# A change to a kernel

A Trainium2 kernel in Tile. Each change is traced through the code before it is run; then its result is given, and at the end why.

## The inputs

From the reference program:

~~~python
D_MODEL = 1024
BATCH = 1
SEQ = 128
DEPTH = 2
DEC_BATCH = 1
DEC_SEQ = 512
PAST_LEN = 128
GRID_W = 64
EPS = 1e-6
GATE_FLOOR = 1e-30
GDN_HEADS = 4
GDN_DK = 64
GDN_DV = 64
GDN_CONV = 5
GDN_CHUNK = 64
GDN_QK = GDN_HEADS * GDN_DK
GDN_W = GDN_HEADS * GDN_DV
GDN_CONV_CH = 2 * GDN_QK + GDN_W
HG_HEADS = 4
HG_DK = 64
HG_DV = 64
HG_CHUNK = 64
HG_QK = HG_HEADS * HG_DK
HG_W = HG_HEADS * HG_DV
MLA_HEADS = 4
MLA_Q_RANK = 384
MLA_KV_RANK = 256
MLA_NOPE = 128
MLA_ROPE = 64
MLA_DV = 128
MLA_QK = MLA_NOPE + MLA_ROPE
MLA_W = MLA_HEADS * MLA_DV
ROPE_BASE = 10000.0
Q_BLOCK = 128
MIX_W = GDN_W + HG_W + MLA_W
IN_SIZES = (GDN_QK, GDN_QK, GDN_W, GDN_W, 2 * GDN_HEADS, 2 * GDN_HEADS,
            HG_QK, HG_W, 2 * HG_QK, HG_W,
            MLA_Q_RANK, MLA_KV_RANK, MLA_ROPE)
IN_DIM = sum(IN_SIZES)
D_FF = -(-8 * D_MODEL // (3 * 256)) * 256
kernel_name = 'hybrid_gdn_hgrn2_mla_diffusion_step'
F32 = jnp.float32
~~~

The reference program's inputs, by name, type and shape:

~~~text
x_prompt: float32 [1, 128, 1024]
x_sample: float32 [1, 512, 1024]
cache_mla_ckv: float32 [1, 2, 128, 256]
cache_mla_krope: float32 [1, 2, 128, 64]
state_gdn: float32 [1, 2, 2, 4, 64, 64]
state_hgrn: float32 [1, 2, 2, 4, 64, 64]
c: float32 [1, 1024]
c_ctx: float32 [1024]
w_ada: float32 [2, 1024, 6144]
b_ada: float32 [2, 6144]
g_pre_mix: float32 [2, 1024]
g_post_mix: float32 [2, 1024]
g_pre_ffn: float32 [2, 1024]
g_post_ffn: float32 [2, 1024]
w_in: float32 [2, 1024, 3024]
w_out: float32 [2, 1024, 1024]
gdn_conv_w: float32 [2, 768, 5]
gdn_a_log: float32 [2, 2, 4]
gdn_dt_bias: float32 [2, 2, 4]
gdn_norm_w: float32 [2, 64]
hgrn_lb: float32 [2, 256]
hgrn_norm_w: float32 [2, 64]
mla_q_norm_w: float32 [2, 384]
mla_w_uq: float32 [2, 384, 768]
mla_kv_norm_w: float32 [2, 256]
mla_w_ukv: float32 [2, 256, 1024]
w_ffn_in: float32 [2, 1024, 5632]
w_ffn_out: float32 [2, 2816, 1024]
~~~

## The kernel

This version passes the check below. Parts that the changes do not touch are left out, as marked.

~~~python
import math
from contextlib import ExitStack
import numpy as np
import concourse.bass as bass
import concourse.tile as tile
from concourse import mybir
F32 = mybir.dt.float32
F32R = mybir.dt.float32r
U32 = mybir.dt.uint32
AF = mybir.ActivationFunctionType
ALU = mybir.AluOpType
AX = mybir.AxisListType
L = 2
D = 1024
KD = 8
TS, TP, TC = 512, 128, 128
NT = TS + TP
HALF = NT // 2
NC = NT // 64
NCS = TS // 64
NFF = 22
EPS = 1e-6
FLOOR = 1e-30
HALVES = ((0, HALF), (HALF, NT), (HALF, TS), (TS, NT))
SEGS = (((0, HALF, 0),), ((HALF, TS, 0), (TS, NT, 1)), ((HALF, TS, 0),), ((TS, NT, 1),))
BASE = (0, HALF, HALF, HALF)
WHOLE = tuple(enumerate(HALVES[:2]))
def local(piece):
    a, b = HALVES[piece]
    return slice(a - BASE[piece], b - BASE[piece])
QSCALE = 192 ** -0.5
HP = (slice(0, 64), slice(64, 128))
BUFS = {"h": 8, "r": 12, "w0": 7, "w1": 7}
NRAW = 3
WK = 4
WPRI = 20000
GPRI = 8000
ORDER = "g0 g1 i0|2*e0 i1+L0|2*m0+e1 P0|f0 a0|m1+f1"
ALAG, BLAG = 3, 1
NSP, NFILL, NPACE = 6, 8, 8
AD0, AD1 = 7, 7
SPRI = 5000
NKEEP = 6
GR = (1, 2), (1, 2)
MPRI = 8000
HPRI = 0
KPRI = 0
CPRI = 8000
T_Q, T_K, T_V, T_Z = 0, 1, 2, 3
W_AB = 8
FIRST = ((W_AB, ("g0", "g1")), (T_Z, ("g0", "g1")))
W_HG = 9
W_CQ = 19
W_CKV = 22
N_WIN = 24
V_GPM, V_GOM, V_GPF, V_GOF, V_BADA = 0, 8, 16, 24, 32
V_CONV, V_GNW, V_HNW, V_QNW, V_KNW = 80, 110, 111, 112, 115
V_ALOG, V_DT = 117, 121
NVEC = 125
C_ID, C_OBD, C_L, C_U, C_GM, C_LU = 0, 128, 256, 512, 640, 1024
C_SEL, C_PERM, C_DUP = 1152, 1168, 1296
NCST = 1552
def shape_constants():
# ... lines 64 to 67 left out
    c[:, C_ID:C_ID + 128] = np.eye(128)
    c[:, C_OBD:C_OBD + 128] = same
    c[:, C_L:C_L + 128] = same & (t[:, None] > t[None, :])
    c[:, C_L + 128:C_L + 256] = same & (t[:, None] < t[None, :])
    i = np.arange(64)
    c[:, C_U:C_U + 64] = t[:, None] <= i[None, :]
    c[:, C_U + 64:C_U + 128] = t[:, None] >= i[None, :]
    r, q = t[:, None], i[None, :]
    c[:, C_GM:C_GM + 64] = r == q
    for n, b in enumerate((2, 4, 8, 16, 32)):
        blk = (r // (2 * b)) == (q // (2 * b))
        lo = blk & ((r // b) % 2 == 1) & ((q // b) % 2 == 0)
# ... lines 80 to 96 left out
def rope_tables():
    rows = TS // 64
    row = np.repeat(np.arange(rows, dtype=np.float32), 64)
    col = np.tile(np.arange(64, dtype=np.float32), rows)
# ... lines 101 to 106 left out
    st = sn[:, f // 32, f % 16].T * np.where((f // 16) % 2 == 0, -1.0, 1.0)[:, None]
# ... lines 108 to 111 left out
def gview(arr, g):
    return arr[:, g, 0:NCS] if g < 2 else arr[:, :, NCS:NC]
def pview(t, g):
    if g < 2:
        return t.rearrange("p (c t) -> p c t", t=64)
    return t[:, 0:256].rearrange("p (d c t) -> p d c t", d=2, t=64)
def flat3(ap):
    return ap.rearrange("p c t -> p (c t)")
def all_mask(m):
    return m.unsqueeze(2).to_broadcast([128, 2, NC, 64])
def all_scal(s):
    return s.unsqueeze(3).to_broadcast([128, 2, NC, 64])
def units(g):
    if g < 2:
        return [(g, c, c * 64) for c in range(NCS)]
    return [(d, NCS + c, (d * 2 + c) * 64) for d in range(2) for c in range(NC - NCS)]
def two(ap, i0, i1):
    st = i1 - i0
    if st > 0:
        return ap[:, i0:i1 + 1:st]
    return ap[:, i0:(i1 - 1 if i1 > 0 else None):st]
class Builder:
    def __init__(self, ctx, tc, I, O, dbg=None):
        self.tc, self.nc, self.I, self.O = tc, tc.nc, I, O
        self.dbg = dbg
        mk = lambda n, **k: ctx.enter_context(tc.tile_pool(name=n, bufs=1, **k))
        self.cp = mk("const")
        self.rp = mk("region")
        self.wp = mk("weights")
        self.sp = mk("small")
        self.pp = mk("psum", space=bass.MemoryType.PSUM)
        self.dp = mk("dram", space=bass.MemoryType.DRAM)
# ... lines 144 to 146 left out
    def nm(self, s):
        self.uid += 1
        return f"{s}_{self.uid}"
    def blk(self, shape, dt=F32, tag=None):
        tag = tag or self.btag
        return self.rp.tile(list(shape), dt, tag=tag, name=self.nm(tag), bufs=BUFS[tag])
    def use(self, ptag, btag):
        self.ptag, self.btag = ptag, btag
    def small(self, tag, shape, bufs=1, dt=F32):
        return self.sp.tile(shape, dt, tag=tag, name=self.nm(tag), bufs=bufs)
    def ps(self, shape=(128, 512), tag=None):
        tag = tag or self.ptag
        if tag == "g":
            self.alt = 1 - getattr(self, "alt", 0)
            tag = f"g{self.alt}"
        return self.pp.tile(list(shape), F32, tag=tag, name=self.nm("m"), bufs=2)
    def tap(self, name, ap):
        if self.dbg is not None:
            self.dbg(self.nc, name, ap)
    def setup(self):
        nc, I = self.nc, self.I
        nc.scalar.preload_act_table_set("natural_log_exp_and_others")
        ct = self.small("ct", [128, KD, 2])
        nc.sync.dma_start(out=ct, in_=I["cT"])
        self.cst = self.cp.tile([128, NCST], F32, name="cst")
        nc.sync.dma_start(out=self.cst[:, 0:C_OBD], in_=I["cst"][:, 0:C_OBD])
        self.vec = self.cp.tile([128, L, NVEC], F32, name="vec")
        nc.sync.dma_start(out=self.vec, in_=I["vecs"])
        c = self.cst
        self.ident = c[:, C_ID:C_ID + 128]
        self.obd = c[:, C_OBD:C_OBD + 128]
        self.Lm = c[:, C_L:C_L + 256].rearrange("p (d j) -> p d j", d=2)
        self.U = c[:, C_U:C_U + 128].rearrange("p (d j) -> p d j", d=2)
        self.GM = c[:, C_GM:C_GM + 384].rearrange("p (b j) -> p b j", b=6)
        self.lo16, self.up16 = c[:, C_LU:C_LU + 64], c[:, C_LU + 64:C_LU + 128]
        self.sel = c[:, C_SEL:C_SEL + 16].rearrange("p (h j) -> p h j", h=2)
        self.perm = c[:, C_PERM:C_PERM + 128]
        self.dup = c[:, C_DUP:C_DUP + 256].rearrange("p (r j) -> p r j", r=2)
        self.onesD = self.cp.tile([128, 128], F32, name="onesD")
        nc.vector.memset(self.onesD, 1.0 / D)
        self.epst = self.cp.tile([128, 1], F32, name="epst")
        nc.vector.memset(self.epst, EPS)
        self.onet = self.cp.tile([128, 1], F32, name="onet")
        nc.vector.memset(self.onet, 1.0)
        self.drP = [self.dp.tile([8, 2 * NC, 16, 16], F32, name=f"drP{i}") for i in range(2)]
        self.drT = [self.dp.tile([8, 2 * NC, 16, 16], F32, name=f"drT{i}") for i in range(2)]
        self.xd = [self.dp.tile([128, KD, NT], F32, name=f"xd{i}") for i in range(3)]
        self.mods, self.mod = {}, {}
        e = self.small("ce", [128, KD, 2])
        nc.scalar.activation(e, ct, AF.Exp, scale=-1.0)
        nc.vector.tensor_scalar_add(e, e, 1.0)
        nc.vector.reciprocal(e, e)
        self.sc = self.cp.tile([128, KD, 32], F32, name="silu_c")
        nc.vector.memset(self.sc, 0.0)
        nc.vector.tensor_tensor(out=self.sc[:, :, 0:2], in0=ct, in1=e, op=ALU.mult)
        lb = self.small("lbe", [128, L, 2])
        nc.sync.dma_start(out=lb, in_=I["lb"])
        mxl = self.small("lbm", [128, 2])
        nc.vector.tensor_tensor(out=mxl, in0=lb[:, 0], in1=lb[:, 1], op=ALU.max)
        for l in range(L):
            nc.vector.tensor_tensor(out=lb[:, l], in0=lb[:, l], in1=mxl, op=ALU.subtract)
        nc.scalar.activation(lb, lb, AF.Exp)
        sm = self.small("lbs", [128, 2])
        nc.vector.tensor_tensor(out=sm, in0=lb[:, 0], in1=lb[:, 1], op=ALU.add)
        nc.vector.reciprocal(sm, sm)
        self.lb = self.cp.tile([128, L, 2], F32, name="lbounds")
        self.lb1 = self.cp.tile([128, L, 2], F32, name="lbounds1")
        g = self.small("lbg", [128, L, 2])
        for l in range(L):
            nc.vector.tensor_tensor(out=g[:, l], in0=lb[:, l], in1=sm, op=ALU.mult)
# ... lines 217 to 220 left out
    def ada(self, l, groups, tag, btag, depth):
# ... lines 222 to 224 left out
        if l not in self.mods:
            self.mods[l] = self.small("mods", [128, 48, 2], bufs=2)
        mods = self.mods[l]
        for ng in groups:
# ... lines 229 to 239 left out
            unit += 1
            nc.scalar.activation(row, acc, AF.Copy)
            tp = self.ps(tag=tag)
            for b in range(4):
# ... lines 244 to 249 left out
                                        in1=bv.unsqueeze(2).to_broadcast([128, 4, 2]), op=ALU.add)
            self.ada_end(l, ng)
    def start(self, xs, tag, btag, depth):
        nc, I = self.nc, self.I
        ring = [self.blk([128, 2, 512], tag=btag) for _ in range(depth)]
        unit = 0
        bada = self.vec[:, 0, V_BADA:V_BADA + 16].rearrange("p (q f b) -> p q f b", q=2, f=2)
        gpm = self.vec[:, 0, V_GPM:V_GPM + 8].rearrange("p (f b) -> p f b", f=2)
        h = [(self.wide("h", F32R), self.wide("h", F32R)) for _ in range(2)]
        for f in range(2):
            acc = self.ps((64, 512), tag)
            for k in range(KD):
                for q in range(2):
                    raw = ring[unit // 2 % depth][:, unit % 2]
                    unit += 1
                    nc.sync.dma_start(out=raw, in_=I["w_ada"][0, 0, k, f + 2 * q])
                    nc.tensor.matmul(acc[32 * q:32 * q + 32, :], lhsT=self.sc[:, k, :], rhs=raw,
                                     start=(k == 0), stop=(k == KD - 1), tile_position=(0, 32 * q))
            row = self.small("row", [64, 512], bufs=1)
            nc.scalar.activation(row, acc, AF.Copy)
            tp = self.ps((128, 4, 2, 32), tag)
            for b in range(4):
                nc.tensor.transpose(tp[:, b].rearrange("p q r -> p (q r)"), row[:, b * 128:(b + 1) * 128], self.ident[0:64, 0:64])
            md = self.small("md", [128, 2, 4, 2], bufs=2)
            for q in range(2):
                nc.vector.tensor_tensor(out=md[:, q], in0=tp[:, :, q, 0:2],
                                        in1=bada[:, q, f].unsqueeze(2).to_broadcast([128, 4, 2]), op=ALU.add)
            G = self.small("mg", [128, 4, 2], bufs=2)
            nc.vector.tensor_scalar_add(G, md[:, 1], 1.0)
            nc.vector.tensor_tensor(out=G, in0=G, in1=gpm[:, f].unsqueeze(2).to_broadcast([128, 4, 2]), op=ALU.mult)
            for s in range(2):
                self.modulate(xs[s], h[s], G, md[:, 0], s, f * 4)
        nc.sync.dma_start(out=self.cst[:, C_OBD:], in_=I["cst"][:, C_OBD:])
        return h
    def ada_end(self, l, ng):
        nc = self.nc
        mods = self.mods[l]
        def gv(off):
            return self.vec[:, l, off:off + 8].unsqueeze(2).to_broadcast([128, 8, 2])
        def gain(nme, sc, off):
            t = self.small(nme, [128, 8, 2], bufs=2)
            nc.vector.tensor_scalar_add(t, sc, 1.0)
            nc.vector.tensor_tensor(out=t, in0=t, in1=gv(off), op=ALU.mult)
            return t
        def gate(nme, gt, off):
            t = self.small(nme, [128, 8, 2], bufs=2)
            nc.vector.tensor_tensor(out=t, in0=gt, in1=gv(off), op=ALU.mult)
            return t
        m = self.mod.setdefault(l, {})
        if ng == 0:
            m["sh1"] = mods[:, 0:8]
            m["G1"] = gain("G1", mods[:, 8:16], V_GPM)
        if ng == 1:
            m["sh2"] = mods[:, 24:32]
            m["P1"] = gate("P1", mods[:, 16:24], V_GOM)
        if ng == 2:
            m["G2"] = gain("G2", mods[:, 32:40], V_GPF)
            m["P2"] = gate("P2", mods[:, 40:48], V_GOF)
    def after(self, inst, earlier):
        dep = mybir.DependencyInfo(mybir.DependencyClass.NoSync, mybir.DependencyReason.DATA)
        self.tc.add_manual_dep(inst.ins, earlier.ins.name, dep, reason="activation table order")
    def rstd_from(self, dst, src, scale=1.0):
        nc = self.nc
        ln = nc.scalar.activation(dst, src, AF.Ln, bias=self.epst, scale=scale)
        if self.table is not None:
            self.after(ln, self.table)
            self.table = None
        nc.scalar.activation(dst, dst, AF.Exp, scale=-0.5)
    def stat(self, btag):
        return self.blk([128, 4, HALF], tag=btag)
    def stat_add(self, st, src, k, sl=slice(0, HALF)):
        nc = self.nc
        t = st[:, 1 + k % 2, sl] if k else st[:, 0, sl]
        nc.scalar.activation(t, src, AF.Square)
        if k:
            nc.vector.tensor_tensor(out=st[:, 0, sl], in0=st[:, 0, sl], in1=t, op=ALU.add)
    def stat_end(self, st, tag, sl=slice(0, HALF)):
        ps = self.ps((128, sl.stop - sl.start), tag)
        self.nc.tensor.matmul(ps, lhsT=self.onesD, rhs=st[:, 0, sl], start=True, stop=True)
        rs = st[:, 3, sl]
        self.rstd_from(rs, ps)
        return rs
    def wide(self, btag, dt=F32):
        ts = [self.blk([128, 4, HALF], dt, btag) for _ in range(2)]
        return lambda k: ts[k // 4][:, k % 4]
    def x_load(self, src, half, btag):
        a, b = HALVES[half]
        ts = [self.blk([128, 4, HALF], tag=btag) for _ in range(2)]
        for g in range(2):
            self.nc.sync.dma_start(out=ts[g], in_=src[:, 4 * g:4 * g + 4, a:b])
        return ts, (lambda k: ts[k // 4][:, k % 4])
    def x_store(self, dst, half, ts):
        a, b = HALVES[half]
        for g in range(2):
            self.nc.sync.dma_start(out=dst[:, 4 * g:4 * g + 4, a:b], in_=ts[g])
    def unit(self, x, half, tag, btag):
        st = self.stat(btag)
        for k in range(KD):
            self.stat_add(st, x(k), k)
        rs = self.stat_end(st, tag)
        for k in range(KD):
            self.nc.vector.tensor_tensor(out=x(k), in0=x(k), in1=rs, op=ALU.mult)
    def modulate(self, x, h, G, sh, half, k0):
        nc = self.nc
        h0 = HALVES[half][0]
        for i in range(4):
            xk, hk, lk = x(k0 + i), h[0](k0 + i), h[1](k0 + i)
            for (a, b, s) in SEGS[half]:
                v, hi = xk[:, a - h0:b - h0], hk[:, a - h0:b - h0]
                nc.scalar.activation(hi, v, AF.Identity, bias=sh[:, i, s:s + 1], scale=G[:, i, s:s + 1])
                nc.vector.tensor_scalar(out=v, in0=v, scalar1=G[:, i, s:s + 1], scalar2=sh[:, i, s:s + 1], op0=ALU.mult, op1=ALU.add)
            nc.vector.tensor_tensor(out=lk, in0=xk, in1=hk.bitcast(F32), op=ALU.subtract)
    def norm_mod(self, x, st, G, sh, half, tag):
# ... lines 363 to 366 left out
        for k in range(KD):
            u = self.small("u", [128, HALF], bufs=2)
            for (a, b, s) in SEGS[half]:
                a, b = a - h0, b - h0
# ... lines 371 to 379 left out
    def post_norm(self, x, y, st, P, piece, tag, nxt=None):
        nc = self.nc
        sl = local(piece)
        rs = self.stat_end(st, tag, sl)
        for k in range(KD):
            for (a, b, s) in SEGS[piece]:
                v = y(k)[:, a - BASE[piece]:b - BASE[piece]]
                nc.vector.scalar_tensor_tensor(out=v, in0=v, scalar=P[:, k, s:s + 1], in1=st[:, 3, a - BASE[piece]:b - BASE[piece]],
                                               op0=ALU.mult, op1=ALU.mult)
            nc.vector.tensor_tensor(out=x(k)[:, sl], in0=x(k)[:, sl], in1=y(k)[:, sl], op=ALU.add)
            if nxt is not None:
                self.stat_add(nxt, x(k), k)
    def split(self, hi, lo, src):
        self.nc.scalar.activation(hi, src, AF.Copy)
        self.nc.vector.tensor_tensor(out=lo, in0=src, in1=hi.bitcast(F32), op=ALU.subtract)
    def weights(self, dram, nk, keep=None, again=False):
        nc = self.nc
        with self.tc.high_priority(offset=WPRI):
            raw = self.wp.tile([128, WK * 128], F32, tag="raw", name=self.nm("raw"), bufs=NRAW)
            wh = self.wp.tile([128, WK, 128], F32R, tag="wh", name=self.nm("wh"), bufs=2)
            wl = keep if keep is not None else self.wp.tile([128, WK, 128], F32R, tag="wl", name=self.nm("wl"), bufs=2)
            r3 = raw.rearrange("p (k n) -> p k n", n=128)
            nc.sync.dma_start(out=r3[:, :nk], in_=dram)
            if again:
                nc.scalar.activation(wh[:, :nk], r3[:, :nk], AF.Copy)
            else:
                self.split(wh[:, :nk], wl[:, :nk], r3[:, :nk])
        return wh, wl
    def gemm_acc(self, ps, dram, rhs, nk, k0, keep=None, again=False):
        n = min(WK, nk - k0)
        wh, wl = self.weights(dram[:, k0:k0 + n], n, None if keep is None else keep[:, k0:k0 + n], again)
        for k in range(n):
            kk = k0 + k
            for i, (w, e) in enumerate(((wh, 0), (wh, 1), (wl, 0))):
                for h in ps:
                    self.nc.tensor.matmul(ps[h], lhsT=w[:, k], rhs=rhs(e, kk, h),
                                          start=(kk == 0 and i == 0), stop=(kk == nk - 1 and i == 2))
    def gemm_ps(self, halves, tags=("g0", "g1")):
        return {h: self.pp.tile([128, HALVES[h][1] - HALVES[h][0]], F32, tag=tags[h % 2], name=self.nm("g"), bufs=2) for h in halves}
    def gemm(self, dram, rhs, nk, halves=(0, 1), keep=None, again=False):
        ps = self.gemm_ps(halves)
        for k0 in range(0, nk, WK):
            self.gemm_acc(ps, dram, rhs, nk, k0, keep, again)
        return ps
    def out(self, ps, dst):
        for h, p in ps.items():
            a, b = HALVES[h]
            self.nc.scalar.activation(dst[:, a:b], p, AF.Copy)
    def log_sigmoid(self, dst, src, t):
        nc = self.nc
        nc.scalar.activation(t, src, AF.Abs)
        nc.scalar.activation(t, t, AF.Exp, scale=-1.0)
        nc.scalar.activation(t, t, AF.Ln, bias=self.onet)
        nc.vector.scalar_tensor_tensor(out=dst, in0=src, scalar=0.0, in1=t, op0=ALU.min, op1=ALU.subtract)
    def gates(self, l, ps):
        nc = self.nc
        mkab = self.mkab
        for h, (a, b) in WHOLE:
            nc.scalar.activation(mkab[0:80, a:b], ps[h][0:80], AF.Copy)
        ab = self.ps((128, NC, 8))
        for c in range(NC):
            for hp in range(2):
                nc.tensor.matmul(ab[hp * 64:hp * 64 + 64, c], lhsT=mkab[64:80, c * 64:c * 64 + 64],
                                 rhs=self.sel[64:80, hp], start=True, stop=True)
        abv = ab.rearrange("p c (y n) -> p y n c", y=2)
        def bc(ap):
            return ap.unsqueeze(2).to_broadcast([128, 4, NC])
        xa = self.small("ga_x", [128, 2, 4, NC])
        nc.vector.tensor_tensor(out=xa[:, 0], in0=abv[:, 0], in1=bc(self.vec[:, l, V_DT:V_DT + 4]), op=ALU.add)
        nc.vector.tensor_scalar_mul(xa[:, 1], abv[:, 1], -1.0)
        t = self.small("ga_t", [128, 2, 4, NC])
        nc.scalar.activation(t, xa, AF.Abs)
        nc.scalar.activation(t, t, AF.Exp, scale=-1.0)
        nc.scalar.activation(t, t, AF.Ln, bias=self.onet)
        nc.vector.scalar_tensor_tensor(out=t, in0=xa, scalar=0.0, in1=t, op0=ALU.max, op1=ALU.add)
        beta = self.small("beta", [128, 4, NC])
        nc.scalar.activation(beta, t[:, 1], AF.Exp, scale=-1.0)
        na = self.small("ga_n", [128, 4])
        nc.scalar.activation(na, self.vec[:, l, V_ALOG:V_ALOG + 4], AF.Exp)
        nc.vector.tensor_scalar_mul(na, na, -1.0)
        g = self.small("gates", [128, 4, NC])
        nc.vector.tensor_tensor(out=g, in0=t[:, 0], in1=bc(na), op=ALU.mult)
        cg = self.ps((128, 3, 4, NC))
        for d in range(2):
            for pr in range(2):
                u = pr * 2 + d
                nc.tensor.matmul(cg[:, 0, u], lhsT=self.Lm[:, d], rhs=g[:, u], start=True, stop=True)
                nc.tensor.matmul(cg[:, 2, u], lhsT=self.Lm[:, 1 - d], rhs=g[:, u], start=True, stop=True)
        nc.tensor.matmul(cg[:, 1].rearrange("p n c -> p (n c)"), lhsT=self.obd, rhs=g.rearrange("p n c -> p (n c)"),
                         start=True, stop=True)
        eg = self.small("eg", [128, 3, 4, NC])
        nc.vector.tensor_tensor(out=eg[:, 2], in0=cg[:, 2], in1=g, op=ALU.add)
        nc.scalar.activation(eg[:, 0:2], cg[:, 0:2], AF.Exp)
        nc.scalar.activation(eg[:, 2], eg[:, 2], AF.Exp)
        nc.vector.tensor_scalar_mul(eg[:, 2], eg[:, 2], -1.0)
        nc.vector.tensor_tensor(out=eg[:, 0], in0=eg[:, 0], in1=beta, op=ALU.mult)
        self.g, self.beta, self.btail, self.egl, self.ngc = g, beta, eg[:, 0], eg[:, 1], eg[:, 2]
        self.tap(f"g{l}", g)
        self.tap(f"beta{l}", beta)
    def conv(self, l, ps, j, cb, acc):
        nc = self.nc
        for a in (0, TS + 2, NT + 4):
            nc.gpsimd.memset(cb[:, a:a + 2], 0.0)
        nc.scalar.activation(cb[:, 2:2 + HALF], ps[0], AF.Copy)
        nc.scalar.activation(cb[:, 2 + HALF:2 + TS], ps[1][:, 0:TS - HALF], AF.Copy)
        nc.scalar.activation(cb[:, 4 + TS:4 + NT], ps[1][:, TS - HALF:HALF], AF.Copy)
        w = lambda i: self.vec[:, l, V_CONV + j * 5 + i:V_CONV + j * 5 + i + 1]
        nc.vector.tensor_scalar_mul(acc, cb[:, 0:NT + 2], w(0))
        for i in range(1, 5):
            nc.vector.scalar_tensor_tensor(out=acc, in0=cb[:, i:i + NT + 2], scalar=w(i), in1=acc, op0=ALU.mult, op1=ALU.add)
    def token_major(self, srcs, dsts):
        nc = self.nc
        n = len(srcs)
        jobs = [(w, i) for w in range(n) for i in range(NCS // 2)] + [(w, NCS // 2) for w in range(n)]
        e = 0
        while jobs:
            w0, i0 = jobs[0]
            if i0 < NCS // 2:
                cur, jobs = jobs[:4], jobs[4:]
            else:
                cur, jobs = jobs, []
            t = self.ps((128, len(cur), 128))
            for k, (w, i) in enumerate(cur):
                nc.tensor.transpose(t[:, k], srcs[w](i), self.ident)
            for cp in range(2):
                for hp in range(2):
                    s = t[cp * 64:cp * 64 + 64, :, hp * 64:hp * 64 + 64]
                    if i0 < NCS // 2:
                        outs = [(dsts[w0][hp * 64:hp * 64 + 64, cp:NCS:2], s)]
                    else:
                        outs = [(dsts[w][hp * 64:hp * 64 + 64, NCS + cp], s[:, k]) for k, (w, i) in enumerate(cur)]
                    for o_, s_ in outs:
                        e += 1
                        if e % 3:
                            nc.scalar.activation(o_, s_, AF.Copy)
                        else:
                            nc.vector.tensor_copy(o_, s_)
    def gdn_raw(self, l, pr, inp, KQ, VT):
        nc = self.nc
        segs = ((0, TS, 0), (TS, NT, 2))
        for j in (T_Z, T_K, T_Q, T_V):
# ... lines 521 to 524 left out
                    self.log_sigmoid(z, ps[h], VT[:, 0, a:b])
                    nc.scalar.activation(z, z, AF.Exp)
                    nc.vector.tensor_tensor(out=z, in0=z, in1=ps[h], op=ALU.mult)
                continue
            cb = self.blk([128, NT + 6])
            acc = self.blk([128, NT + 2])
            e = cb[:, 0:NT + 2]
            self.conv(l, ps, j * 2 + pr, cb, acc)
            self.log_sigmoid(e, acc, e)
            nc.scalar.activation(e, e, AF.Exp)
            if j == T_V:
                for a, b, o in segs:
                    nc.vector.tensor_tensor(out=VT[:, 0, a:b], in0=acc[:, a + o:b + o], in1=e[:, a + o:b + o], op=ALU.mult)
                continue
            nc.vector.tensor_tensor(out=acc, in0=acc, in1=e, op=ALU.mult)
            nc.scalar.activation(e, acc, AF.Square)
            for a, b, o in segs:
                ss = self.ps((128, b - a))
                nc.tensor.matmul(ss, lhsT=self.obd, rhs=e[:, a + o:b + o], start=True, stop=True)
                self.rstd_from(e[:, a + o:b + o], ss)
                c0, c1 = a // 64, b // 64
                nc.vector.scalar_tensor_tensor(
                    out=KQ[:, 1 - j, c0:c1], in0=acc[:, a + o:b + o].rearrange("p (c t) -> p c t", t=64),
                    scalar=0.125 if j == T_Q else 1.0, in1=e[:, a + o:b + o].rearrange("p (c t) -> p c t", t=64),
                    op0=ALU.mult, op1=ALU.mult)
        self.tap(f"KQ{l}{pr}", KQ)
    def gdn_main(self, l, pr, KQ, VT):
        nc = self.nc
        u0 = pr * 2
        flat = lambda ap: ap.rearrange("p d c t -> p (d c t)")
        beta, btail, egl, ngc, g = (ap[:, u0:u0 + 2] for ap in (self.beta, self.btail, self.egl, self.ngc, self.g))
        E = self.blk([128, 2, NC, 64])
        EG = self.blk([128, 2, NC, 64])
        gU = self.blk([128, 2, NC, 64])
        nc.vector.tensor_tensor(out=gU, in0=all_mask(self.U), in1=all_scal(g), op=ALU.mult)
        for gi in range(3):
            for which, dst in ((0, E), (1, EG)):
                t = self.ps()
                if gi < 2:
                    r = gU[:, gi, 0:NCS].rearrange("p c t -> p (c t)")
                    nc.tensor.matmul(t, lhsT=self.Lm[:, gi] if which == 0 else self.obd, rhs=r, start=True, stop=True)
                elif which == 0:
                    for d in range(2):
                        nc.tensor.matmul(t[:, d * 128:d * 128 + 128], lhsT=self.Lm[:, d],
                                         rhs=gU[:, d, NCS:].rearrange("p c t -> p (c t)"), start=True, stop=True)
                else:
                    nc.tensor.matmul(pview(t, 2), lhsT=self.obd, rhs=gU[:, :, NCS:], start=True, stop=True)
                nc.scalar.activation(gview(dst, gi), pview(t, gi), AF.Exp)
        P = self.blk([128, 2, NC, 64])
        nc.vector.tensor_tensor(out=P, in0=E, in1=all_scal(beta), op=ALU.mult)
        nc.vector.tensor_tensor(out=E, in0=E, in1=all_mask(self.U), op=ALU.mult)
        for c0 in range(0, NC, 4):
            n = min(4, NC - c0)
            t = self.ps((128, n, 2, 64))
            for c in range(n):
                for h in HP:
                    nc.tensor.matmul(t[h, c], lhsT=KQ[h, 0, c0 + c], rhs=KQ[h, :, c0 + c], start=True, stop=True)
            for w, dst in ((0, P), (1, E)):
                for d in range(2):
                    o = dst[:, d, c0:c0 + n]
                    nc.vector.tensor_tensor(out=o, in0=o, in1=t[:, :, w], op=ALU.mult)
        att = E
        self.tap(f"P{l}{pr}", P)
        self.tap(f"att{l}{pr}", att)
        drP, drT = self.drP[pr], self.drT[pr]
        for gp in range(8):
            b = gp % 4
            nc.sync.dma_start(out=drP[gp].rearrange("u j i -> j u i"),
                              in_=P[gp * 16:gp * 16 + 16].rearrange("p d c t -> p (d c) t")[:, :, b * 16:b * 16 + 16])
        lanes = self.blk([128, 2, 2, 16, 16])
        LN, W = lanes[:80, 0], lanes[:80, 1]
        lanes2 = self.blk([128, 2, 2, 16, 16])
        A = lanes2[:80, 0]
        lane_io = lambda dr, d: dr[:, d * NC:d * NC + NC].rearrange("g c j i -> g c (j i)")
        for d in range(2):
            nc.sync.dma_start(out=LN[:, d].rearrange("p j i -> p (j i)"), in_=lane_io(drP, d))
        X = self.blk([128, 2, NC, 64])
        nc.gpsimd.memset(X, 0.0)
        nc.gpsimd.memset(W, 0.0)
        nc.gpsimd.memset(W.rearrange("p d r s -> p d (r s)")[:, :, ::17], 1.0)
# ... lines 605 to 619 left out
        K_, V = KQ[:, 1], VT[:, 0].rearrange("p (c t) -> p c t", t=64)
        self.token_major([lambda i: KQ[:, 0, 2 * i:2 * i + 2].rearrange("p c t -> p (c t)"), lambda i: VT[:, 0, i * 128:i * 128 + 128]], [K_, V])
        QD = EG
        PZ = self.blk([128, 2, NC, 64])
# ... lines 624 to 627 left out
        Y = self.blk([128, 2, NC, 64])
        nc.vector.transpose(flat(Y), flat(X))
        TR = self.blk([128, 2, NC, 64])
        fs_ = lambda ap, w: ap.rearrange("p c (b f i) -> p (c b) f i", b=2, f=2)[:, :, w]
        for w in range(2):
            nc.vector.tensor_copy(fs_(TR[:, 0], w), fs_((X[:, 0], Y[:, 1])[w], w))
            nc.vector.tensor_copy(fs_(TR[:, 1], w), fs_((X[:, 1], Y[:, 0])[w], w))
        grp = ((0, NCS), (NCS, NC))
        for a, b in grp:
            t = self.ps((128, b - a, 64))
            for c in range(a, b):
                for h in HP:
                    nc.tensor.matmul(t[h, c - a], lhsT=Pc[h, c], rhs=TR[h, 0, c], start=True, stop=True)
            nc.scalar.activation(Z[:, a:b], t, AF.Copy, scale=-1.0)
            t = self.ps((128, b - a, 64))
            for c in range(a, b):
                for h in HP:
                    nc.tensor.matmul(t[h, c - a], lhsT=TR[h, 1, c], rhs=Z[h, c], start=True, stop=True)
            nc.vector.copy_predicated(X[:, 0, a:b], msk(self.lo16, b - a).bitcast(U32), t)
            nc.vector.copy_predicated(Y[:, 1, a:b], msk(self.up16, b - a).bitcast(U32), t)
        T0, T1 = X[:, 0], Y[:, 1]
        R = self.blk([128, 2, NC, 64])
# ... lines 650 to 652 left out
        for c in range(NC):
            for b in (0, 64):
                lo, up = slice(b, b + 32), slice(b + 32, b + 64)
                nc.tensor.matmul(t[up, c], lhsT=P[lo, 0, c, 32:64], rhs=T0[lo, c, 0:32], start=True, stop=True)
                nc.tensor.matmul(t[lo, c], lhsT=P[up, 1, c, 0:32], rhs=T1[up, c, 32:64], start=True, stop=True)
        Ws = Z[:, :, 0:32]
        nc.scalar.activation(Ws, t, AF.Copy)
        t = self.ps((128, NC, 32))
        for c in range(NC):
            for b in (0, 64):
                lo, up = slice(b, b + 32), slice(b + 32, b + 64)
                nc.tensor.matmul(t[lo, c], lhsT=Ws[up, c], rhs=R[up, 0, c, 32:64], start=True, stop=True)
                nc.tensor.matmul(t[up, c], lhsT=Ws[lo, c], rhs=R[lo, 1, c, 0:32], start=True, stop=True)
        for b in (0, 64):
            lo, up = slice(b, b + 32), slice(b + 32, b + 64)
            nc.vector.tensor_scalar_mul(R[lo, 0, :, 32:64], t[lo], -1.0)
            nc.scalar.activation(R[up, 1, :, 0:32], t[up], AF.Copy, scale=-1.0)
        self.tap(f"R{l}{pr}", R)
        SH = self.blk([128, 2, NC, 64])
        VN = self.blk([128, 2, NC, 64])
# ... lines 673 to 676 left out
        bc2 = lambda ap: ap.unsqueeze(2).to_broadcast([128, 2, 64])
        nc.sync.dma_start(out=two(SHf, 0, NC + NCS - 1), in_=self.I["gst"][l, :, :, pr])
        nc.vector.memset(two(SHf, NCS, 2 * NC - 1), 0.0)
        for step in range(NCS):
            for c0, n in ((0, NCS), (NCS, NC - NCS)):
                if step >= n:
                    continue
# ... lines 684 to 687 left out
                for d in range(2):
                    for h in HP:
                        nc.tensor.matmul(ks[h, d], lhsT=KQ[h, 0, cs[d]], rhs=SH[h, d, cs[d]], start=True, stop=True)
                r = self.small(f"st_r{pr}", [128, 2, 64], bufs=1)
                for d in range(2):
                    nc.vector.scalar_tensor_tensor(out=r[:, d], in0=ks[:, d], scalar=ngc[:, d, cs[d]:cs[d] + 1], in1=V[:, cs[d]],
                                                   op0=ALU.mult, op1=ALU.add)
                xx = self.ps((128, 2, 64))
                for d in range(2):
                    for h in HP:
                        nc.tensor.matmul(xx[h, d], lhsT=R[h, d, cs[d]], rhs=r[h, d], start=True, stop=True)
                if not (last and c0 == 0):
                    vt = self.small(f"st_v{pr}", [128, 2, 64], bufs=1)
                    nc.vector.tensor_tensor(out=vt, in0=xx, in1=bc2(two(bt, i0, i1)), op=ALU.mult)
                nc.vector.tensor_tensor(out=two(VNf, i0, i1), in0=xx, in1=bc2(two(bf, i0, i1)), op=ALU.mult)
                if last and c0 == 0:
                    continue
                ds = self.ps((128, 2, 64))
                for d in range(2):
                    for h in HP:
                        nc.tensor.matmul(ds[h, d], lhsT=K_[h, cs[d]], rhs=vt[h, d], start=True, stop=True)
                if last:
                    sto = self.small("stout", [128, 2, 64], bufs=2)
                for d in range(2):
                    dst = sto[:, d] if last else SH[:, d, cs[d] + 1 - 2 * d]
# ... lines 713 to 717 left out
    def mix_out(self, dst, terms):
        nc = self.nc
        for c0, c1 in ((0, NCS), (NCS, NC)):
            n = c1 - c0
            ot = self.ps((128, n * 64))
            for c in range(c0, c1):
                for h in HP:
                    o = ot[h, (c - c0) * 64:(c - c0) * 64 + 64]
                    ts = terms(h, c)
                    for i, (a, b) in enumerate(ts):
                        nc.tensor.matmul(o, lhsT=a, rhs=b, start=(i == 0), stop=(i == len(ts) - 1))
                yield
            nc.scalar.activation(dst[:, c0 * 64:c1 * 64], ot, AF.Copy)
    def hgrn_raw(self, l, pr, inp, st, halves):
        nc = self.nc
# ... lines 733 to 740 left out
        for half in halves:
            a, b = HALVES[half]
            u = self.small("u", [128, HALF], bufs=2)
            self.log_sigmoid(gate[:, a:b], ps[half], u)
            nc.scalar.activation(gate[:, a:b], gate[:, a:b], AF.Exp)
    def hgrn_main(self, l, pr, qv, f):
        nc = self.nc
        Q, VT = qv[:, 0], qv[:, 1]
        lb, lb1 = self.lb[:, l, pr:pr + 1], self.lb1[:, l, pr:pr + 1]
        grp = ((0, NCS), (NCS, NC))
        QP = self.blk([128, 2, NT])
        KS = self.blk([128, 2, NT])
# ... lines 753 to 758 left out
        nc.scalar.activation(f, f, AF.Exp)
        nc.scalar.activation(KS, KS, AF.Copy, scale=lb1)
        nc.scalar.activation(f, f, AF.Identity, scale=lb1, bias=lb)
        nc.vector.tensor_scalar_max(f, f, FLOOR)
        AV = self.blk([128, 2, NC, 64])
        att, VK = AV[:, 0], AV[:, 1]
        KT = self.blk([128, 2, NC, 64])
        self.token_major([lambda i: VT[:, i * 128:i * 128 + 128]], [VK])
        def halves_of(t, c, h, b):
            v = t[h, 0, c * 64:c * 64 + 64]
            return bass.AP(v.tensor, v.offset, [[v.ap[0][0], 64], [2 * b, 32 // b], [NT + b, 2], [1, b]])
        def merge(lhs, rhs, mask):
            for a, b in grp:
                t = self.ps((128, b - a, 64))
                for c in range(a, b):
                    for h in HP:
                        o = t[h, c - a]
                        r = rhs(c, h)
                        if len(r.shape) > 2:
                            o = o.rearrange("p (n s b) -> p n s b", n=r.shape[1], s=2)
                        nc.tensor.matmul(o, lhsT=lhs(c, h), rhs=r, start=True, stop=True)
                if mask is None:
                    nc.scalar.activation(att[:, a:b], t, AF.Copy)
                else:
                    nc.vector.copy_predicated(att[:, a:b], mask.unsqueeze(1).to_broadcast([128, b - a, 64]).bitcast(U32), t)
# ... lines 784 to 798 left out
        for bi in range(6):
            b = 1 << bi
            KM = pair[:, 1 - bi % 2]
            for s in range(2):
                nc.scalar.activation(sides(KM, b)[s], sides(KS[:, s], b)[s], AF.Copy)
            merge(lambda c, h: KM[h, cc(c)], lambda c, h: halves_of(QP, c, h, b), None if bi == 0 else self.GM[:, bi])
            if bi == 0:
                merge(lambda c, h: kd[h, cc(c)], lambda c, h: Q[h, cc(c)], self.GM[:, 0])
            T = prod[b]
# ... lines 808 to 817 left out
        SH = self.blk([128, 2, NC, 64])
        SHf = SH.rearrange("p d c t -> p (d c) t")
        nc.sync.dma_start(out=two(SHf, 0, NC + NCS - 1), in_=self.I["hst"][l, :, :, pr])
        nc.vector.memset(two(SHf, NCS, 2 * NC - 1), 0.0)
        sto = self.small("stout", [128, 2, 64], bufs=2)
        for gi in range(3):
            kv = self.ps()
            for d, c, k in units(gi):
                for h in HP:
                    nc.tensor.matmul(kv[h, k:k + 64], lhsT=KT[h, d, c], rhs=VK[h, c], start=True, stop=True)
            us = units(gi)
            for d in ((gi,) if gi < 2 else (0, 1)):
                seq = [u for u in us if u[0] == d]
                if d == 1:
                    seq = seq[::-1]
                for n, (_, c, k) in enumerate(seq):
                    last = n == len(seq) - 1
                    if last and gi < 2:
                        continue
                    dst = sto[:, d] if last else SH[:, d, c + (1 if d == 0 else -1)]
# ... lines 838 to 842 left out
    def finish_mixer(self, o, g, nw, btag):
# ... lines 844 to 847 left out
        for h, (a, b) in WHOLE:
            ss = self.ps((128, HALF))
            nc.tensor.matmul(ss, lhsT=self.obd, rhs=work[:, a:b], start=True, stop=True)
            self.rstd_from(work[:, a:b], ss, scale=1.0 / 64)
        nc.vector.scalar_tensor_tensor(out=o, in0=o, scalar=nw, in1=work, op0=ALU.mult, op1=ALU.mult)
        nc.vector.tensor_tensor(out=o, in0=o, in1=g, op=ALU.mult)
        self.split(mix[:, 0], mix[:, 1], o)
        return mix
    def rms_tiles(self, l, raw, off, ss):
        nc = self.nc
        n = len(raw)
        for a, b in HALVES[:2]:
            ps = self.ps((128, HALF), "g")
            nc.tensor.matmul(ps, lhsT=self.onesD, rhs=ss[:, a:b], start=True, stop=True)
            rs = ss[:, a:b]
            self.rstd_from(rs, ps, scale=float(D) / (n * 128))
            for k in range(n):
                nc.vector.scalar_tensor_tensor(out=raw[k][:, a:b], in0=raw[k][:, a:b], scalar=self.vec[:, l, off + k:off + k + 1],
                                               in1=rs, op0=ALU.mult, op1=ALU.mult)
    def mla_raw(self, l, ml, inp, sums):
        nc = self.nc
        for raw, w0, off, ss in ((ml[0], W_CKV, V_KNW, sums[:, 0]), (ml[1], W_CQ, V_QNW, sums[:, 1])):
            for k, dst in enumerate(raw):
                ps = inp(w0 + k)
                with self.tc.high_priority(offset=MPRI):
                    self.out(ps, dst)
                    for h, (a, b) in WHOLE:
                        if k == 0:
                            nc.scalar.activation(ss[:, a:b], dst[:, a:b], AF.Square)
                            continue
                        sq = self.small("su", [128, HALF], bufs=2)
                        nc.scalar.activation(sq, dst[:, a:b], AF.Square)
                        nc.vector.tensor_tensor(out=ss[:, a:b], in0=ss[:, a:b], in1=sq, op=ALU.add)
# ... lines 881 to 883 left out
    def mla_proj(self, l, ckv, cq):
        nc = self.nc
        I = self.I
# ... lines 887 to 894 left out
        cxh = self.blk([128, 2, 2, TC + TP], F32R, "r")
        self.split(cxh[:, 0, :, 0:TC], cxh[:, 1, :, 0:TC], cx)
        for k in range(2):
            with self.tc.high_priority(offset=CPRI):
                self.split(ch[k][:, 0], ch[k][:, 1], ckv[k][:, 0:TS])
            with self.tc.high_priority(offset=CPRI):
                self.split(cxh[:, 0, k, TC:], cxh[:, 1, k, TC:], ckv[k][:, TS:NT])
        ko = TS + TC
        kraw = self.blk([128, ko + TP + TS])
        t = kraw[:, ko + TP:]
        kraw = kraw[:, 0:ko + TP]
        for w in range(2):
            for a, b in ((0, TS), (TS, NT)):
                if w == 1 and a == TS:
                    continue
                ps = self.ps((128, b - a))
                nc.tensor.matmul(ps, lhsT=self.dup[0:64, w], rhs=self.mkab[0:64, a:b], start=True, stop=True)
                if a == TS:
                    nc.scalar.activation(kraw[:, ko:], ps, AF.Copy)
                elif w == 0:
                    nc.vector.tensor_tensor(out=kraw[:, 0:TS], in0=rope[:, 0], in1=ps, op=ALU.mult)
                else:
# ... lines 917 to 920 left out
        V = [self.blk([128, 2, 512], tag="r") for j in range(3)]
# ... lines 922 to 924 left out
        with self.tc.high_priority(offset=CPRI):
            self.split(kr[0], kr[1], kraw)
        qh = [self.blk([128, 2, NT], F32R) for _ in range(3)]
        for k in range(3):
            with self.tc.high_priority(offset=CPRI):
                self.split(qh[k][:, 0], qh[k][:, 1], cq[k])
        for h in range(4):
            wh, wl = self.weights(I["w_uk"][l, h], 2)
            ps = [self.pp.tile([128, n], F32, tag=f"g{j}", name=self.nm("g"), bufs=2) for j, n in enumerate((TS, TC + TP))]
            for k in range(2):
                for i, (w, e) in enumerate(((wh, 0), (wh, 1), (wl, 0))):
                    st, sp = (k == 0 and i == 0), (k == 1 and i == 2)
                    nc.tensor.matmul(ps[0], lhsT=w[:, k], rhs=ch[k][:, e], start=st, stop=sp)
                    nc.tensor.matmul(ps[1], lhsT=w[:, k], rhs=cxh[:, e, k], start=st, stop=sp)
            with self.tc.high_priority(offset=KPRI):
                self.split(kn[h][:, 0, 0:TS], kn[h][:, 1, 0:TS], ps[0])
                self.split(kn[h][:, 0, TS:], kn[h][:, 1, TS:], ps[1][:, 0:TC])
                self.split(knp[0][:, h], knp[1][:, h], ps[1][:, TC:])
            yield
        wv = [self.weights(I["w_uv"][l, k].rearrange("p (k n) -> p k n", n=128), WK) for k in range(2)]
        wvh, wvl = ([w[e].rearrange("p k n -> p (k n)") for w in wv] for e in range(2))
        for kt in range(6):
            ps = self.pp.tile([128, 512], F32, tag=f"g{kt % 2}", name=self.nm("g"), bufs=2)
            for k in range(2):
                if kt >= 4:
                    a = [cxh[:, e, k, (kt - 4) * 128:(kt - 3) * 128] for e in range(2)]
                else:
                    a = [ch[k][:, e, kt * 128:kt * 128 + 128] for e in range(2)]
                for i, (x_, w) in enumerate(((a[0], wvh), (a[1], wvh), (a[0], wvl))):
                    nc.tensor.matmul(ps, lhsT=x_, rhs=w[k], start=(k == 0 and i == 0), stop=(k == 1 and i == 2))
            with self.tc.high_priority(offset=KPRI):
# ... lines 956 to 982 left out
    def attention(self, l, state, mix, heads):
# ... lines 984 to 987 left out
        def scores(i, h, qt):
# ... lines 989 to 991 left out
            P = ring["P"][:, i % 2]
# ... lines 993 to 1021 left out
        def spread(i, h, qt, P):
            if i % 2 == 0:
                ring["T"] = self.blk([128, 2, NT], tag="h")
            PT = ring["T"][:, i % 2]
# ... lines 1026 to 1063 left out
    def silu_mul(self, fs, pa, pb):
        nc = self.nc
        for h in pa:
            a, b = HALVES[h]
            u = self.small("su", [128, HALF], bufs=2)
            self.last_silu = nc.scalar.activation(u, pa[h], AF.Silu)
            nc.vector.tensor_tensor(out=u, in0=u, in1=pb[h], op=ALU.mult)
            self.split(fs[:, 0, a:b], fs[:, 1, a:b], u)
    def chain(self, job, steps):
        pace, names = job.split("*") if "*" in job else ("1", job)
        def run():
            for x in names.split("+"):
                g = steps[x[0]](int(x[1]))
                if g is not None:
                    yield from g
        return int(pace), run()
    def together(self, jobs):
        runs = [[n, g, (self.ptag, self.btag)] for n, g in jobs]
        while runs:
            for r in list(runs):
                self.use(*r[2])
                for _ in range(r[0]):
                    if next(r[1], runs) is runs:
                        runs.remove(r)
                        break
                r[2] = (self.ptag, self.btag)
    def layer(self, l, h):
# ... lines 1091 to 1114 left out
        terms, gd, mix, st, mb = [None] * 4, [None] * 2, [None] * 8, [None, None], []
        def gdn(pr):
            self.use(f"c{pr}", f"w{pr}")
            gd[pr] = (rb([128, 2, NC, 64]), rb([128, 2, NT]))
            self.gdn_raw(l, pr, inp, *gd[pr])
            if pr == 0:
                fill(100)
            terms[pr] = self.gdn_main(l, pr, *gd[pr])
        def gdn_end(pr):
            self.use(f"c{pr}", f"w{pr}")
            KQ, VT = gd[pr]
            yield from self.mix_out(VT[:, 0], terms[pr])
            mix[pr] = self.finish_mixer(VT[:, 0], VT[:, 1], self.vec[:, l, V_GNW:V_GNW + 1], f"w{pr}")
        def mla_in():
            r = mb or [rb([128, 2, NT]) for _ in range(2)]
            st[0] = [r[0][:, 0], r[0][:, 1]], [r[1][:, 0], r[1][:, 1], r2[:, 0]]
            yield from self.mla_raw(l, st[0], inp, rb([128, 2, NT]))
        def mla():
            self.use("g", "h")
            st[1] = yield from self.mla_proj(l, *st[0])
        def hgrn_in(pr):
            if hs[pr] is None:
                if hg[0] is None:
                    hg[0] = rb([128, 2, NT])
                hs[pr] = (rb([128, 2, NT]), rb([128, 2, NT]), hg[0][:, pr])
                if not mb:
                    mb.extend(rb([128, 2, NT]) for _ in range(2))
                yield from self.hgrn_raw(l, pr, inp, hs[pr], (0, 1))
            else:
                yield from self.hgrn_raw(l, pr, inp, hs[pr], (1,))
        def hgrn(pr):
            self.use(f"c{pr}", f"w{pr}")
            terms[2 + pr] = yield from self.hgrn_main(l, pr, hs[pr][0], hs[pr][1])
        def hgrn_end(pr):
            self.use(f"c{pr}", f"w{pr}")
            yield from self.mix_out(hs[pr][0][:, 0], terms[2 + pr])
            mix[2 + pr] = self.finish_mixer(hs[pr][0][:, 0], hs[pr][2], self.vec[:, l, V_HNW:V_HNW + 1], f"w{pr}")
# ... lines 1152 to 1217 left out
    def run(self):
        self.setup()
        xs = [self.x_load(self.I["xT"], s, "r")[1] for s in range(2)]
        for s in range(2):
            self.unit(xs[s], s, f"c{s}", "w1")
        h = self.start(xs, "c0", "w0", 7)
        for l in range(L):
            h = self.layer(l, h)
def body(tc, I, O, dbg=None):
    with ExitStack() as ctx:
        Builder(ctx, tc, I, O, dbg).run()
# ... lines 1229 to 1236 left out
    def vec(n, cols):
        return f[n].reshape(L, cols, 128).transpose(2, 0, 1)
    def dup(v):
        return np.concatenate([v, v], axis=1).T[:, :, None]
    cw = f["gdn_conv_w"].reshape(L, 6, 128, 5).transpose(2, 0, 1, 3).reshape(128, L, 30)
    def perhead(v):
        o = v.reshape(L, 2, 2, 2).transpose(3, 0, 2, 1).reshape(2, L, 4)
        return np.repeat(o, 64, axis=0)
# ... lines 1245 to 1257 left out
    def take(n, i0, n_):
        return w[:, :, off[n][0] + i0:off[n][0] + i0 + n_]
# ... lines 1260 to 1268 left out
    def tiles(m):
        l, k, n = m.shape
        return m.reshape(l, k // 128, 128, n // 128, 128).transpose(0, 3, 2, 1, 4)
# ... lines 1272 to 1284 left out
    def st(v):
        return v[0].reshape(L, 2, 2, 2, 64, 64).transpose(0, 3, 4, 1, 2, 5).reshape(L, 128, 2, 2, 64)
# ... lines 1287 to 1291 left out
_OUTS = {"yT": (128, KD, NT), "ckv": (L, 128, 2, TP), "kr": (L, 64, TP), "gst": (L, 128, 2, 2, 64), "hst": (L, 128, 2, 2, 64)}
def results(r):
    y = np.asarray(r["yT"]).transpose(2, 1, 0).reshape(NT, D)
    ckv = np.asarray(r["ckv"]).transpose(0, 3, 2, 1).reshape(1, L, TP, 256)
    kr = np.asarray(r["kr"]).transpose(0, 2, 1)[None]
    def st(v):
        return np.ascontiguousarray(np.asarray(v).reshape(L, 2, 64, 2, 2, 64).transpose(0, 3, 4, 1, 2, 5).reshape(1, L, 2, 4, 64, 64))
    return (np.ascontiguousarray(y[None, TS:]), np.ascontiguousarray(y[None, :TS]), np.ascontiguousarray(ckv),
            np.ascontiguousarray(kr), st(r["gst"]), st(r["hst"]))
def kernel(**inputs):
# ... lines 1302 to 1305 left out
    for name, a in layout(inputs).items():
        arrays[f"in_{name}_dram"] = a
        I[name] = nc.dram_tensor(f"in_{name}_dram", a.shape, mybir.dt.from_np(a.dtype), kind="ExternalInput").ap()
    for name, shape in _OUTS.items():
        O[name] = nc.dram_tensor(f"out_{name}_dram", shape, F32, kind="ExternalOutput").ap()
# ... lines 1311 to 1315 left out
~~~

## The check

Each version is built for the chip and then run in the instruction-level simulator with its race detector on. The run must end, and the outputs must be finite and agree with the reference within bounds. A version can fail by a data race, a semaphore race, a deadlock, NaN or inf, wrong values, a read of memory that it has not written, or a refusal by the build. The simulator fills memory that was never written with NaN and refuses most reads of bytes that still belong to an earlier tile. Tile gives a tile its slot at its first write; tiles of one tag take their slots in the order in which the code first writes them, while other ready work may be reordered; a deadlock over slots is found when the kernel is built.

## Change 1, to the kernel above

~~~diff
--- before.py
+++ after.py
@@ -180,6 +180,10 @@
         self.GM = c[:, C_GM:C_GM + 384].rearrange("p (b j) -> p b j", b=6)
         self.lo16, self.up16 = c[:, C_LU:C_LU + 64], c[:, C_LU + 64:C_LU + 128]
         self.sel = c[:, C_SEL:C_SEL + 16].rearrange("p (h j) -> p h j", h=2)
+        cr = self.cp.tile([128, 384], F32R, name="cstr")
+        nc.scalar.activation(cr[:, 0:256], c[:, C_L:C_L + 256], AF.Copy)
+        nc.scalar.activation(cr[:, 256:384], c[:, C_OBD:C_OBD + 128], AF.Copy)
+        self.LmR, self.obdR = cr[:, 0:256].rearrange("p (d j) -> p d j", d=2), cr[:, 256:384]
         self.perm = c[:, C_PERM:C_PERM + 128]
         self.dup = c[:, C_DUP:C_DUP + 256].rearrange("p (r j) -> p r j", r=2)
         self.onesD = self.cp.tile([128, 128], F32, name="onesD")
@@ -473,6 +477,10 @@
         nc.scalar.activation(eg[:, 2], eg[:, 2], AF.Exp)
         nc.vector.tensor_scalar_mul(eg[:, 2], eg[:, 2], -1.0)
         nc.vector.tensor_tensor(out=eg[:, 0], in0=eg[:, 0], in1=beta, op=ALU.mult)
+        gh = self.small("gh", [128, 4, NC], dt=F32R)
+        gl = self.small("gl", [128, 4, NC], dt=F32R)
+        self.split(gh, gl, g)
+        self.g2 = gh, gl
         self.g, self.beta, self.btail, self.egl, self.ngc = g, beta, eg[:, 0], eg[:, 1], eg[:, 2]
         self.tap(f"g{l}", g)
         self.tap(f"beta{l}", beta)
@@ -555,20 +563,25 @@
         beta, btail, egl, ngc, g = (ap[:, u0:u0 + 2] for ap in (self.beta, self.btail, self.egl, self.ngc, self.g))
         E = self.blk([128, 2, NC, 64])
         EG = self.blk([128, 2, NC, 64])
-        gU = self.blk([128, 2, NC, 64])
-        nc.vector.tensor_tensor(out=gU, in0=all_mask(self.U), in1=all_scal(g), op=ALU.mult)
+        gU = []
+        for part in self.g2:
+            gU.append(self.blk([128, 2, NC, 64], F32R))
+            nc.vector.tensor_tensor(out=gU[-1], in0=all_mask(self.U), in1=all_scal(part.bitcast(F32)[:, u0:u0 + 2]), op=ALU.mult)
         for gi in range(3):
             for which, dst in ((0, E), (1, EG)):
                 t = self.ps()
-                if gi < 2:
-                    r = gU[:, gi, 0:NCS].rearrange("p c t -> p (c t)")
-                    nc.tensor.matmul(t, lhsT=self.Lm[:, gi] if which == 0 else self.obd, rhs=r, start=True, stop=True)
-                elif which == 0:
+                for i, gu in enumerate(gU):
+                    st, sp = i == 0, i == 1
+                    if gi < 2:
+                        r = gu[:, gi, 0:NCS].rearrange("p c t -> p (c t)")
+                        nc.tensor.matmul(t, lhsT=self.LmR[:, gi] if which == 0 else self.obdR, rhs=r, start=st, stop=sp)
+                    elif which == 1:
+                        nc.tensor.matmul(pview(t, 2), lhsT=self.obdR, rhs=gu[:, :, NCS:], start=st, stop=sp)
+                if gi == 2 and which == 0:
                     for d in range(2):
-                        nc.tensor.matmul(t[:, d * 128:d * 128 + 128], lhsT=self.Lm[:, d],
-                                         rhs=gU[:, d, NCS:].rearrange("p c t -> p (c t)"), start=True, stop=True)
-                else:
-                    nc.tensor.matmul(pview(t, 2), lhsT=self.obd, rhs=gU[:, :, NCS:], start=True, stop=True)
+                        for i, gu in enumerate(gU):
+                            nc.tensor.matmul(t[:, d * 128:d * 128 + 128], lhsT=self.LmR[:, d],
+                                             rhs=gu[:, d, NCS:].rearrange("p c t -> p (c t)"), start=i == 0, stop=i == 1)
                 nc.scalar.activation(gview(dst, gi), pview(t, gi), AF.Exp)
         P = self.blk([128, 2, NC, 64])
         nc.vector.tensor_tensor(out=P, in0=E, in1=all_scal(beta), op=ALU.mult)
~~~

### Trace

1. The diff, hunk by hunk.
 - Hunk 1, `setup`: a new const-pool tile `cr`, `[128, 384]` F32R (1536 bytes per partition). Two ScalarE copies fill it, from `c[:, C_L:C_L + 256]` (columns 256 to 511 of `self.cst`) and `c[:, C_OBD:C_OBD + 128]` (columns 128 to 255). New names `LmR`, `obdR`.
 - Hunk 2, `gates`: small tiles `gh`, `gl`, `[128, 4, NC]` F32R, bufs 1, written by `self.split(gh, gl, g)`; new name `self.g2`.
 - Hunk 3, `gdn_main`: `gU` becomes a list of two F32R blocks under tag `w0` or `w1`. The matmuls use `LmR`/`obdR` against the high and low parts, accumulating in the PSUM tile `t`.

2. Hunk 1, source bytes. Question: who writes columns 128 to 511 of `self.cst` before the two copies? Inside `setup` the tile is created by `self.cst = self.cp.tile([128, NCST], F32, name="cst")`, followed by `nc.sync.dma_start(out=self.cst[:, 0:C_OBD], in_=I["cst"][:, 0:C_OBD])`. With `C_OBD = 128`, that DMA fills columns 0 to 127 only, the identity. The next DMA fills `self.vec`, a different tile. Then come `c = self.cst` and a run of slices, which are access patterns and move no data. The new activations are issued among those slices.

3. Where the rest of `cst` is written. The only printed write to those columns is near the end of `start`: `nc.sync.dma_start(out=self.cst[:, C_OBD:], in_=I["cst"][:, C_OBD:])`. `run` calls `self.setup()` first, then `x_load`, then `unit`, then `self.start(xs, "c0", "w0", 7)`. So in program order the load of columns 128 to 1551 comes after both new copies. The lines left out of `setup` (217 to 220) stand after the copies, at the `lb` bounds, so they cannot fill the columns first. `__init__` runs before the `cst` tile exists.

4. Could Tile hold the copies back until the later DMA has landed? It derives dependencies from access history in trace order. When the activations are traced, the history of `cst` holds one write, to columns 0 to 127, which does not overlap columns 128 to 511. No read-after-write edge arises. The DMA traced later sees an earlier read of the same bytes and gets a write-after-read edge: it waits for the copies. The order is therefore fixed as copy first, load second. A rearrangement by the scheduler cannot swap them, and this is not an unordered race.

5. What the copies read. `cst` is a const-pool tile that takes its slot at the first write, the identity DMA, and columns 128 to 511 in that slot have had no write by this kernel. The simulator's fill there is NaN. Both activations read only such bytes: 256 columns for `LmR`, 128 for `obdR`, on all 128 partitions. The read is of memory never written, on every schedule. The finding stands at the second and third lines of hunk 1.

6. Does the passing code have the same early read? `self.obd`, `self.Lm`, `self.U` and the others are only views made in `setup`. Their first printed uses are in `gates` (`lhsT=self.Lm[:, d]`), `gdn_raw` and later, all reached from `self.layer(l, h)`, which follows `start`. In `start` itself only `self.ident` is read, as `self.ident[0:64, 0:64]`, columns 0 to 63. The split of the `cst` load is consistent with those uses; the new copies alone step across it.

7. Hunk 1, legality and space. ScalarE reading fp32 SBUF and writing F32R SBUF with `AF.Copy` is the form used in `split` and `weights`. `cr` adds 1536 bytes per partition; the total cannot be formed because several tiles are in omitted lines.

8. Hunk 2. `split(gh, gl, g)` writes `gh` by activation and `gl` as `g` minus `gh.bitcast(F32)`, after `g` is written by the `tensor_tensor` with `bc(na)`. Each is 4 × 10 × 4 = 160 bytes per partition with NC = 640 / 64 = 10. One buffer per tag means layer 1's `gh` replaces layer 0's; layer 0's last readers are the `gU` multiplies in both `gdn_main(0)` and `gdn_main(1)`. `self.g` is already single-buffered under "gates" with reads in the same place, and the new split follows `g` in the code, so the release order matches. No finding.

9. Hunk 3, masks and widths. For pair `pr`, `part.bitcast(F32)[:, u0:u0 + 2]` is `[128, 2, 10]`; `all_scal` broadcasts it to `[128, 2, 10, 64]`, matching the block. The mask entries are 0 or 1, so multiplying keeps the rounded high part. The low part was written as F32R and keeps its value times 0 or 1. `Lm` and `obd` hold 0/1 values, so rounding them would cost nothing had they been loaded.

10. Hunk 3, accumulation groups. For gi = 0, which = 0: i = 0 issues `start=True`, i = 1 `stop=True`, over 512 columns, one bank of 2 KiB. For gi = 1, which = 1: the same with `obdR`. For gi = 2, which = 1: both parts go to `pview(t, 2)`, 256 columns. For gi = 2, which = 0: the first loop issues nothing, and the later loop finishes d = 0 (both parts, columns 0 to 127) before d = 1 starts (columns 128 to 255). The Trainium skill's PSUM page says that a first matmul clears the written-bits of the whole bank but not its data; because d = 0 is closed before d = 1 clears them, its sum survives.

11. Hunk 3, slots. Tags `w0`/`w1` have 7 buffers each. First writes now run `gU[0]`, `gU[1]`, E, EG, then P, one more block than before. In code order the live set at that point is at most `gU` twice, E, EG and P, five; `KQ` and `VT` come from `rb`, whose definition is omitted. The last readers of the `cb` and `acc` blocks of `gdn_raw` precede in the code and do not depend on these blocks, so their slots can come free. Later demand can reuse both `gU` slots after the six exponentials' matmuls. No cycle is visible in the printed lines.

12. Weighing. The read of unwritten `cst` columns occurs at the very start of the run, in `setup`, on every schedule. If the simulator let it pass, NaN would enter `LmR` and `obdR`, then E and EG, as a consequence of that same read. The rest of the change traces clean. The forecast is a failure whose first sign is the two `cr` copies reading memory that was never written.

Verdict before the run: it reads memory that it has not written, or goes out of bounds (chance of passing: 3 in 100).

### Result

The version read memory that it had not written, or went out of bounds.

~~~text
RuntimeError: Attempt to read data for sbuf tensor cst_75 (id: 7) accessed memory that's uninitialized
~~~

## Trying a fix

Steps 2 to 5 found this fault: `cst_75` is the `self.cst` tile, and the uninitialized bytes are its columns 128 to 511, read by the two `cr` copies. The repair places those copies after the load that ends `start`; moving them leaves the split load alone.

~~~diff
--- before.py
+++ after.py
@@ -181,8 +181,4 @@
         self.lo16, self.up16 = c[:, C_LU:C_LU + 64], c[:, C_LU + 64:C_LU + 128]
         self.sel = c[:, C_SEL:C_SEL + 16].rearrange("p (h j) -> p h j", h=2)
-        cr = self.cp.tile([128, 384], F32R, name="cstr")
-        nc.scalar.activation(cr[:, 0:256], c[:, C_L:C_L + 256], AF.Copy)
-        nc.scalar.activation(cr[:, 256:384], c[:, C_OBD:C_OBD + 128], AF.Copy)
-        self.LmR, self.obdR = cr[:, 0:256].rearrange("p (d j) -> p d j", d=2), cr[:, 256:384]
         self.perm = c[:, C_PERM:C_PERM + 128]
         self.dup = c[:, C_DUP:C_DUP + 256].rearrange("p (r j) -> p r j", r=2)
@@ -285,4 +281,8 @@
                 self.modulate(xs[s], h[s], G, md[:, 0], s, f * 4)
         nc.sync.dma_start(out=self.cst[:, C_OBD:], in_=I["cst"][:, C_OBD:])
+        cr = self.cp.tile([128, 384], F32R, name="cstr")
+        nc.scalar.activation(cr[:, 0:256], self.cst[:, C_L:C_L + 256], AF.Copy)
+        nc.scalar.activation(cr[:, 256:384], self.cst[:, C_OBD:C_OBD + 128], AF.Copy)
+        self.LmR, self.obdR = cr[:, 0:256].rearrange("p (d j) -> p d j", d=2), cr[:, 256:384]
         return h
     def ada_end(self, l, ng):
~~~

Traced after the load, both copies wait for it, and `layer` is entered only after `start` has defined `LmR` and `obdR`. The failing version had already been built, so the 1536 bytes of `cr` and the extra `gU` block fit; the move adds no tile. What remains is a numerical or scheduling fault that the early stop hid, such as the two-part sums in `gdn_main`. The masks are exact and the groups close in order, so a pass is expected. Chance of passing: 88 in 100.

The patched version passed the check.

The run confirms that the copies read loaded columns once they stand behind the last load in `start`, and that the rest of the change passes with them in the simulator; the patched version was not run on a chip. This cures the fault and gives up no part of the change. The copies now wait for that load, as they must. Hunks 2 and 3 passed together with the moved copies, so neither is proven alone.

## Why change 1 failed

The deciding rule is the check's: a ScalarE copy's read of SBUF bytes never written is refused. Tile's edges follow the code's order of accesses, so a load written after a read cannot supply it. Before the change, `self.Lm` and `self.obd` were only views in `setup`, with their printed uses in the layers, after `start`. On a chip, not shown here, `LmR` and `obdR` would be copies of whatever SBUF held in those columns, since nothing printed rewrites `cr`.

The trace in hindsight. Steps 2 to 5 hold and decided the case. Step 3 rightly set aside the left-out lines of `setup`, since they come after the copies. The patched version settles the open doubts for the simulator: the space for `cr` (step 7), the single-buffered `gh` and `gl` (step 8), the split accumulation (step 10) and the extra block (step 11, which rested in part on the left-out `rb`) passed together, with `cr` at the same size and hunks 2 and 3 unchanged. No second fault appeared.

To carry over. When a change adds or moves an instruction that reads a tile, check which of its bytes have been written earlier in the code; an existing slice of the tile is only a view and does not show that its bytes are there.
